# A change to a kernel

A Trainium2 kernel in raw Bass. Each change is traced through the code before it is run; then its result is given, and at the end why.

## The inputs

From the reference program:

~~~python
D_MODEL = 2048
BATCH = 1
SEQ = 256
DEPTH = 1
Q_BLOCK = 128
HEAD_WIDTH = 128
MLA_HEADS = (D_MODEL // 2) // HEAD_WIDTH
MLA_NOPE_DIM = 128
MLA_ROPE_DIM = 64
MLA_V_DIM = 128
MLA_QK_DIM = MLA_NOPE_DIM + MLA_ROPE_DIM
MLA_Q_RANK = 768
MLA_KV_RANK = 512
MLA_WIDTH = MLA_HEADS * MLA_V_DIM
FOX_HEADS = (D_MODEL // 2) // HEAD_WIDTH
FOX_HEAD_DIM = HEAD_WIDTH
FOX_WIDTH = FOX_HEADS * FOX_HEAD_DIM
D_MIX = MLA_WIDTH + FOX_WIDTH
ROPE_THETA = 10000.0
NORM_EPS = 1e-6
IN_SPLITS = (MLA_Q_RANK, MLA_KV_RANK, MLA_ROPE_DIM, MLA_WIDTH,
             FOX_WIDTH, FOX_WIDTH, FOX_WIDTH, FOX_HEADS, FOX_WIDTH)
D_IN = (MLA_Q_RANK + MLA_KV_RANK + MLA_ROPE_DIM + MLA_WIDTH
        + 4 * FOX_WIDTH + FOX_HEADS)
HEAD_DIM = 128
HEADS_PER_GROUP = 4
DILATED_GROUPS = ((128, 1), (512, 4), (2048, 16))
N_ATT_GROUPS = 3
N_ATT_HEADS = N_ATT_GROUPS * HEADS_PER_GROUP
ATT_WIDTH = N_ATT_HEADS * HEAD_DIM
ATT_OUT_WIDTH = HEADS_PER_GROUP * HEAD_DIM
ROPE_DIM = HEAD_DIM // 4
def setup_inputs(seed=0):
    out = dict(first_inputs(seed))
    for name, value in second_inputs(seed + 1).items():
        if name != "x":
            out[name + "_2"] = value
    return out
def setup_inputs(seed=0):
    import zlib
    import numpy as np
    out = dict(_drawn_inputs(seed))
    spreads = {}
    factors = {'g_q_latent': 8.0,
     'g_kv_latent': 5.775,
     'g_post': 3.767,
     'ffn1_norm_2': 3.575,
     'mix_norm_2': 2.919,
     'sg_ln_g_2': 6.772,
     'sg_ln_b_2': 30.933,
     'sg_b_2': 4.781,
     'ffn2_norm_2': 4.054,
     'b_forget': 57.032}
    for name, (base, spread) in spreads.items():
        noise = np.random.default_rng([zlib.crc32(name.encode()), seed]).standard_normal(out[name].shape)
        drawn = base * np.exp(spread * noise) if base else spread * noise
        out[name] = __import__('jax').numpy.asarray(drawn.astype(out[name].dtype))
    for name, factor in factors.items():
        out[name] = (out[name] * factor).astype(out[name].dtype)
    return out
~~~

## The kernel

This version passes the check below. Parts that the changes do not touch are left out, as marked.

~~~python
# ... lines 1 to 3 stand in the diff
from concourse import mybir
F32 = mybir.dt.float32
F32R = mybir.dt.float32r
I32 = mybir.dt.int32
ACT = mybir.ActivationFunctionType
ALU = mybir.AluOpType
AX = mybir.AxisListType
P = 128
D = 2048
SEQ = 256
HALVES = SEQ // P
W = 512
KD = D // P
CHUNKS = D // W
FF = 5632
KF = FF // P
FF_CHUNKS = FF // W
QUAD = 32
QUADS = P // QUAD
TURN = HALVES * W // QUADS
# ... lines 24 to 47 left out
TILES = 2
RING = 4
AHEAD = 3
G_D = KD // TILES
GAINS = {"pre": 0, "lat": 16, "ffn1": 26, "mix": 42, "ffn2": 58, "sg_b": 74}
# ... lines 53 to 59 left out
FOURS = 2
FOUR_PARTS = ("four_left", "four_right", "outer", "inner")
def four(k):
    return [(part, k) for part in FOUR_PARTS]
CHUNK_ORDER = ([("left", k) for k in range(2, 7)] + four(0) + [("left", 7), ("right", 2)] + four(1)
               + [("right", k) for k in range(3, G_D)])
# ... lines 66 to 94 stand in the diff
EX_MLA, EX_FOX, EX_PAIR = 0, [5 + 2 * c for c in range(4)], [6 + 2 * p for p in range(PAIRS)]
EX_LATE, EX_O = [13, 15, 17], [14, 16, 18]
EX_FFN1 = 19
EX_X1 = EX_FFN1 + FF_CHUNKS
# ... lines 99 to 124 left out
    rest, parts = 2 * math.pi, []
    for _ in range(4):
# ... lines 127 to 135 left out
def outer_tiles(m):
    left, right = load_index(m) % RING, load_index(m + 1) % RING
    blocks = (TILES * left, TILES * right + 1)
    if blocks[0] < blocks[1]:
        return slice(blocks[0], blocks[1] + 1, blocks[1] - blocks[0]), 0
    return slice(blocks[1], blocks[0] + 1, blocks[0] - blocks[1]), 1
class Place:
    def __init__(self):
        self.n = dict(group=0, unit=0, job=0, chunk=0, ready=0, score=0, value=0, turn=0, paired=0, sums=0, load=0, made=0)
        self.turn, self.adds = None, {}
    def target(self, what, more=0, times=1, ring=1):
        v = times * ((self.n[what] + more) // ring)
        if self.turn is not None and self.adds.get(what):
            v = v + self.turn * (times * self.adds[what] // ring)
        return v
# ... lines 151 to 159 left out
        self.turn, self.adds = None, {}
def build(nc, x, positions, w_in, w_uq, w_ukv, b_forget, w_out, g_post, ffn1_w_gate_2, ffn1_w_up_2,
# ... lines 162 to 164 left out
    with ctx:
# ... lines 166 to 171 left out
        xres, top = place_at("xres", [P, HALVES, D], F32, top)
        act_hi, top = place_at("act_hi", [P, KD, SEQ], F32R, top)
        act_lo, top = place_at("act_lo", [P, KD, SEQ], F32R, top)
        raw, top = place_at("raw", [P, RING, TILES, W], F32, top)
        whi, top = place_at("whi", [P, RING, TILES, W], F32R, top)
        wlo, top = place_at("wlo", [P, RING, TILES, W], F32R, top)
# ... lines 178 to 219 left out
        CHUNK = HALVES * W
# ... lines 221 to 232 left out
        h_hi, top = place_at("h_hi", [P, KF, SEQ], F32R, region)
        h_lo, top = place_at("h_lo", [P, KF, SEQ], F32R, top)
        g_sb, top = place_at("g_sb", [P, HALVES, W], F32, top)
        h_sb, top = place_at("h_sb", [P, HALVES, W], F32, top)
        h_turned, h_back = top, top + QUADS * TURN * 4
        h_turned, _ = place_at("h_turned", [P, CHUNK], F32, h_turned)
# ... lines 239 to 244 stand in the diff
        sg_hi, top = place_at("sg_hi", [P, SG_GROUPS, SEQ], F32R, region)
        sg_lo, top = place_at("sg_lo", [P, SG_GROUPS, SEQ], F32R, top)
# ... lines 247 to 272 left out
        mix_turned, _ = place_at("mix_turned", [P, CHUNK], F32, top_of_att + CHUNK * 4)
        turned_s, _ = place_at("turned_s", [P, CHUNK], F32, s2_at)
        back_s, _ = place_at("back_s", [P, CHUNK], F32, pt2_at)
# ... lines 276 to 281 left out
        first_rows, _ = place_at("first_rows", [P, CHUNK], F32, top_of_att)
# ... lines 283 to 289 left out
        tr = [ctx.enter_context(nc.psum_tensor(f"tr{i}", [P, W], F32)) for i in range(2)]
        s_ps = ctx.enter_context(nc.psum_tensor("s_ps", [P, W], F32))
        o_ps = ctx.enter_context(nc.psum_tensor("o_ps", [P, W], F32))
        q1, q5, q6, q7 = s_ps, o_ps, tr[0], tr[1]
# ... lines 294 to 296 left out
        hi_ready = sem("hi_ready")
        lo_ready = sem("lo_ready")
        group_used = sem("group_used")
        half_used = sem("half_used")
# ... lines 301 to 305 left out
        chunk_ready = sem("chunk_ready")
        chunk_split = sem("chunk_split")
        post_part, second_chunk = sem("post_part"), sem("second_chunk")
        nc_left, nc_landed = sem("nc_left"), sem("nc_landed")
        turned, turn_left, turn_landed = sem("turned"), sem("turn_left"), sem("turn_landed")
# ... lines 311 to 325 left out
        wsp_in, mfix_in, ln_in, gpost_in, gfinal_in = (sem("wsp_in"), sem("mfix_in"), sem("ln_in"),
                                                       sem("gpost_in"), sem("gfinal_in"))
# ... lines 328 to 333 left out
        four_summed, four_rounded, four_ready = sem("four_summed"), sem("four_rounded"), sem("four_ready")
        q1_copied, q_free, gate_ready, sum_step = sem("q1_copied"), sem("q_free"), sem("gate_ready"), sem("sum_step")
# ... lines 336 to 341 left out
        def _(sp):
            at = Place()
            def load(w, k, col, width=W, extra=None):
                n = load_index(at.n["group"])
                slot = n % RING
                if n >= RING:
                    before = place_of_load(n - RING, at.n["group"])
                    sp.wait_ge(lo_ready, at.target("group", before + 1 - at.n["group"]))
                rows = w[k * TILES * P:(k + 1) * TILES * P, :].rearrange("(t p) n -> p t n", p=P)
                main = width - (HEADS if extra is not None else 0)
                cols = slice(col, col + main) if isinstance(col, int) else bass.ds(col, main)
                sp.dma_start(raw[:, slot, :, 0:main], rows[:, :, cols]).then_inc(raw_in[slot], 16)
                if extra is not None:
                    sp.dma_start(raw[:, slot, :, main:width],
                                 rows[:, :, extra:extra + HEADS]).then_inc(raw_in[slot], 16)
                at.n["group"] += 1
            def unit(w, groups, col, width=W, extra=None):
                for k in range(groups):
                    load(w, k, col, width, extra)
                at.n["unit"] += 1
            def ffn(w_gate, w_up, w_down):
                unit(w_gate, G_D, 0)
                unit(w_up, G_D, 0)
                for i in at.loop(sp, FF_CHUNKS - 1, dict(group=CHUNK_GROUPS, unit=2)):
                    for kind, k in CHUNK_ORDER:
                        if kind in ("left", "four_left"):
                            load(w_gate, k, i * W + W)
                        elif kind in ("right", "four_right"):
                            load(w_up, k, i * W + W)
# ... lines 371 to 378 stand in the diff
                if half == 0:
                    load(w_in, 0, 0)
# ... lines 381 to 429 left out
        def _(pool):
# ... lines 431 to 472 left out
            pool.wait_ge(group_used, after_ffn1)
            squares = sg_w_2.rearrange("g (a i) (b j) -> b i (g a) j", i=QUAD, j=QUAD)
            for b in range(QUADS):
# ... lines 476 to 481 stand in the diff
                exchange(EX_MIX + i, mix_turned[:], mix_back[i])
# ... lines 483 to 485 left out
            for c in range(SG_W // W):
                cols = slice(c * W, (c + 1) * W)
                pool.wait_ge(ln_centred, c + 1)
                for half in range(HALVES):
                    nc.gpsimd.tensor_tensor(vs2[:, half, cols], vs2[:, half, cols], ln_g[:, cols],
                                            ALU.mult).then_inc(pool_step, 1)
                    n += 1
                    pool.wait_ge(pool_step, n)
                    nc.gpsimd.tensor_tensor(vs2[:, half, cols], vs2[:, half, cols], ln_b[:, cols],
                                            ALU.add).then_inc(ln_done, 1)
# ... lines 496 to 510 left out
        def _(pe):
            at = Place()
            at.n["post_hi"], chunks_split = POST_HI, [0]
            def groups(count, hi, lo, width=W, opening_from=None, between=None, ends_by_half=0):
# ... lines 515 to 552 left out
                for j in range(opens, count - ends_by_half):
# ... lines 554 to 559 left out
                    if opening_from == POST_OPENED and j % 2 == 0:
                        pe.wait_ge(chunk_split, chunks_split[0] + j // 2 + 1)
# ... lines 562 to 564 left out
                    pe.wait_ge(lo_ready, at.target("group", 1))
# ... lines 566 to 568 left out
                    last.then_inc(group_used, 1)
# ... lines 570 to 573 left out
                if ends_by_half:
                    last.then_inc(half_used, 1)
                for j in range(count - ends_by_half, count):
                    half_group(j, 1).then_inc(group_used, 1)
# ... lines 578 to 584 stand in the diff
                first_group = at.n["group"]
                def plain(pair, k):
                    return [(pair[:, half, :], hi[:, TILES * k + t, half * P:(half + 1) * P],
                             lo[:, TILES * k + t, half * P:(half + 1) * P], t)
                            for t in range(TILES) for half in range(HALVES)]
                def block(bank, half, tile, t):
# ... lines 591 to 597 stand in the diff
                    if kind == "right":
                        return plain(right, k)
# ... lines 600 to 603 left out
                    if kind == "outer":
                        t1 = outer_tiles(m - 2)[1]
# ... lines 606 to 620 stand in the diff
                        fresh = str(bank) not in opened_banks
                        opened_banks.append(str(bank))
                        nc.tensor.matmul(bank, left_hi, whi[:, slot, t, :], start=fresh, stop=False,
                                         skip_group_check=True)
# ... lines 625 to 627 left out
                    pe.wait_ge(lo_ready, at.target("group", 1))
                    for bank, left_hi, left_lo, t in terms:
                        last = nc.tensor.matmul(bank, left_hi, wlo[:, slot, t, :], start=False,
                                                stop=uses[str(bank)] == o and t == TILES - 1,
                                                skip_group_check=True)
# ... lines 633 to 638 stand in the diff
                bank = at.n["job"] % 2
# ... lines 640 to 645 left out
            def transpose_chunk(src, col=0, tiles=4, from_input=None):
                if from_input is None:
                    pe.wait_ge(chunk_ready, at.target("ready", 1))
# ... lines 649 to 659 left out
            def h_turns():
                at.n["chunk"] += 1
            def exchanged(chunks=1):
                at.n["ready"] += chunks
                at.n["chunk"] += chunks
# ... lines 665 to 675 left out
            def chunk_is_split():
                pe.wait_ge(chunk_split, at.target("chunk"))
# ... lines 678 to 857 left out
            def ffn(first_one):
# ... lines 859 to 866 left out
                for j in groups(G_D, act_hi, act_lo, opening_from=POST_OPENED if first_one else None,
# ... lines 868 to 871 left out
                    if not first_one and j == 3:
                        exchanged()
                        chunk_is_split()
                        transpose_chunk(xres, 3 * W)
                    if not first_one and j == 5:
# ... lines 877 to 899 stand in the diff
            for i in at.loop(pe, 4, dict(group=2 * G_D, unit=2)):
# ... lines 901 to 954 left out
        def _(act):
# ... lines 956 to 958 left out
            def split_hi(n):
                m = at.n["group"] + n
                if at.turn is None and m >= ALL_GROUPS:
# ... lines 962 to 971 stand in the diff
                    if at.turn is not None:
                        target = target + at.turn * (16 * at.adds.get("load", at.adds["group"]) // RING)
                    act.wait_ge(raw_in[place % RING], target)
# ... lines 975 to 981 stand in the diff
                for j in range(count):
                    if last_split or j < count - 1:
                        split_hi(AHEAD)
# ... lines 985 to 998 stand in the diff
                return acc[at.n["unit"] % 2], acc_free[at.n["unit"] % 2]
# ... lines 1000 to 1039 left out
            def turned_hi(hi, tile, back, gain=None):
                act.wait_ge(turn_landed, at.target("turn", 1, 16 * QUADS))
                at.n["turn"] += 1
                rows = back.rearrange("p (a h k i) -> p h k a i", a=QUADS, h=HALVES, k=4)
                if gain is None:
                    cols = slice(tile, tile + 4) if isinstance(tile, int) else bass.ds(tile, 4)
                    for half in range(HALVES):
                        nc.scalar.activation(
                            hi[:, cols, half * P:(half + 1) * P].rearrange("p k (a i) -> p k a i", a=QUADS),
                            rows[:, half], ACT.Copy).then_inc(tr_hi, 1)
                else:
                    for k in range(4):
                        last = nc.scalar.activation(
                            hi[:, tile + k, :].rearrange("p (h a i) -> p h a i", h=HALVES, a=QUADS), rows[:, :, k], ACT.Copy, scale=gains[:, gain + k:gain + k + 1])
                        if k % 2:
                            last.then_inc(tr_hi, 1)
                at.n["chunk"] += 1
# ... lines 1057 to 1217 left out
            for c in range(CHUNKS):
                for j in groups(G_D, last_split=c < CHUNKS - 1):
# ... lines 1220 to 1223 left out
                    if c == CHUNKS - 1:
                        if j == 2:
                            load_root_table()
                        if j == 4:
                            act.wait_ge(half_used, 1)
# ... lines 1229 to 1234 left out
                        if j == 7:
                            unit_ready()
# ... lines 1237 to 1242 stand in the diff
                    if first_one and j == 0:
                        for part in range(2):
# ... lines 1245 to 1251 left out
                    if j == 7:
                        norm_ready(norm)
# ... lines 1254 to 1265 stand in the diff
                            unit_ready()
                            nc.scalar.activation(g_sb[:, 0, :], q1[:], ACT.Copy).then_inc(q1_copied, 1)
                        if j == LEFT_DONE + 2:
                            act.wait_ge(acc_free[at.n["unit"] % 2], at.target("unit", 0, 2, 2) + 2)
                            for half in range(HALVES):
                                last = nc.scalar.activation(g_sb[:, half, :], g_sb[:, half, :], ACT.Silu,
# ... lines 1272 to 1288 stand in the diff
                    take_root("mix")
                if j == 7:
# ... lines 1291 to 1381 left out
            act.dma_start(out[P:2 * P, 2 * W:3 * W], xres[:, 1, 2 * W:3 * W]).then_inc(out_sent, 16)
        @block.vector
        def _(dve):
            at = Place()
            steps, rotated = [0], [0]
            def settled(instruction):
                steps[0] += 1
                instruction.then_inc(vector_step, 1)
                dve.wait_ge(vector_step, steps[0])
            def split_lo(n):
                m = at.n["group"] + n
                if at.turn is None and m >= ALL_GROUPS:
# ... lines 1394 to 1403 stand in the diff
                if sums_next:
                    inner_sums(m + 1)
            raw_blocks = raw[:].rearrange("p s t n -> p (s t) n")
            def raw_filled(m):
# ... lines 1408 to 1411 left out
                dve.wait_ge(raw_in[n % RING], target)
            def outer_sums(m):
                raw_filled(m)
                raw_filled(m + 1)
                dve.wait_ge(lo_ready, at.target("group", m - 1 - at.n["group"]))
                nc.vector.tensor_tensor(g_sb[:], raw_blocks[:, outer_tiles(m)[0], :],
                                        raw[:, load_index(m + 1) % RING, 0, :].unsqueeze(1).to_broadcast([P, TILES, W]),
# ... lines 1419 to 1425 stand in the diff
                nc.vector.tensor_tensor(h_sb[:, 1, :], h_sb[:, 0, :], raw[:, load_index(m) % RING, 1, :],
# ... lines 1427 to 1460 stand in the diff
                dve.wait_ge(sum_step, at.target("sums"))
            def fours_out():
                unit_ready()
                dve.wait_ge(q1_copied, at.target("paired", 1))
                sum_settled(nc.vector.tensor_tensor(h_sb[:, 1, :], q6[:], g_sb[:, 0, :], ALU.add))
                sum_settled(nc.vector.tensor_tensor(g_sb[:, 1, :], q7[:], h_sb[:, 1, :], ALU.add))
                sum_settled(nc.vector.tensor_tensor(h_sb[:, 0, :], q5[:], h_sb[:, 1, :], ALU.subtract))
                sum_settled(nc.vector.tensor_tensor(h_sb[:, 1, :], q5[:], g_sb[:, 1, :], ALU.subtract))
                dve.sem_inc(q_free, 1)
            def left_out():
                unit_ready()
                nc.vector.tensor_tensor(g_sb[:], acc[at.n["unit"] % 2][:], g_sb[:],
                                        ALU.add).then_inc(acc_free[at.n["unit"] % 2], 2)
            def groups(count, last_split=True):
                for j in range(count):
                    if last_split or j < count - 1:
                        split_lo(AHEAD)
                    at.n["group"] += 1
                    yield j
                at.n["unit"] += 1
            def unit_ready():
                dve.wait_ge(group_used, at.target("group"))
# ... lines 1483 to 1552 left out
            def turn_chunk(dest, source):
                turn_heads(dest, source.rearrange("p a (k d) -> p a k d", d=P))
# ... lines 1555 to 1682 left out
            def add_residual(c, factor):
                unit_ready()
                a, free = pair()
                cols = slice(c * W, (c + 1) * W)
                nc.vector.scalar_tensor_tensor(xres[:, :, cols], a[:], factor, xres[:, :, cols],
                                               ALU.mult, ALU.add).then_inc(free, 2)
                dve.wait_ge(free, at.target("unit", 0, 2, 2) + 2)
                for half in range(HALVES):
                    last = row_stats(stats, c, xres[:, half, cols], half)
                last.then_inc(chunk_ready, 1)
            def add_last_residual(c, factor, half):
                n = NORMS.index("final")
                for part in range(2):
                    cols = slice(part * (W // 2), (part + 1) * (W // 2))
                    own = slice(c * W + cols.start, c * W + cols.stop)
                    nc.vector.scalar_tensor_tensor(xres[:, half, own], acc[at.n["unit"] % 2][:, half, cols], factor,
                                                   xres[:, half, own], ALU.mult, ALU.add).then_inc(last_added, 1)
                dve.wait_ge(rows_squared, 2 * half + 3)
                nc.vector.scalar_tensor_tensor(ms[:, n, half:half + 1], ssq[:, 1, half:half + 1], 1.0 / D,
                                               ms[:, n, half:half + 1], ALU.mult, ALU.add).then_inc(ms_ready, 1)
# ... lines 1703 to 1977 left out
            def final_gain(c):
                cols = slice(c * W, (c + 1) * W)
                for half in range(HALVES):
                    last = nc.vector.tensor_tensor(xres[:, half, cols], xres[:, half, cols], gfinal[:, cols], ALU.mult)
                last.then_inc(final_gained, 1)
            def ffn(norm, first_one):
# ... lines 1984 to 2005 left out
                def gated():
# ... lines 2007 to 2015 left out
                    nc.vector.transpose(h_turned[:].rearrange("p (q m i) -> p m q i", q=QUADS, i=QUAD),
                                        h_sb[:].rearrange("p h (k q j) -> p (h k) q j", q=QUADS, j=QUAD)
                                        ).then_inc(turned, 1)
                def paired_gated():
                    unit_ready()
                    right = (at.n["unit"] + 1) % 2
                    for half in range(HALVES):
                        nc.vector.tensor_tensor(h_sb[:, half, :], acc[right][:, half, :], h_sb[:, half, :],
                                                ALU.add).then_inc(acc_free[right], 1)
                    dve.wait_ge(acc_free[right], at.target("unit", 1, 2, 2) + 2)
                    dve.wait_ge(gate_ready, at.target("paired", 1))
                    for half in range(HALVES):
                        last = nc.vector.scalar_tensor_tensor(h_sb[:, half, :], h_sb[:, half, :], scaled(norm, half),
                                                              g_sb[:, half, :], ALU.mult, ALU.mult)
                    sum_settled(last)
                    nc.vector.transpose(h_turned[:].rearrange("p (q m i) -> p m q i", q=QUADS, i=QUAD),
                                        h_sb[:].rearrange("p h (k q j) -> p (h k) q j", q=QUADS, j=QUAD)
# ... lines 2033 to 2046 stand in the diff
                            left_out()
                        if j == TURNED_AT:
                            turned_lo(h_hi, h_lo, i * 4, h_back[:])
# ... lines 2050 to 2077 stand in the diff
            def heads_out(c):
                cols = slice(c * W, (c + 1) * W)
# ... lines 2080 to 2087 left out
                        for i in range(4)])
                dve.wait_ge(rope_ready, rotated[0])
# ... lines 2090 to 2095 stand in the diff
                    mean_square("mix", stats, 4, EPS_RMS)
                    row_scale("mix")
# ... lines 2098 to 2274 left out
    mix = np.zeros((P, 832), f)
    for i, d in enumerate(DILATIONS):
        before = (s >= t) if d == 1 else ((t - s) % d == 0)
# ... lines 2278 to 2301 left out
        args.append(nc.dram_tensor(name, a.shape, mybir.dt.from_np(a.dtype), kind="ExternalInput").ap())
# ... lines 2303 to 2306 left out
~~~

## The check

Each version is built for the chip and then run in the instruction-level simulator with its race detector on. The run must end, and the outputs must be finite and agree with the reference within bounds. A version can fail by a data race, a semaphore race, a deadlock, NaN or inf, wrong values, a read of memory that it has not written, or a refusal by the build. The simulator fills memory that was never written with NaN and refuses most reads of bytes that still belong to an earlier tile. The race detector takes semaphore waits and drains, with what follows from them, as order. Queue order serves between TensorE's matmuls and transposes, except in the row-tile case below; on another engine it does not order a compute instruction's write after an earlier compute instruction's read, whatever the distance. It also counts as data races, when nothing orders them, two engines on one PSUM bank and 32-partition quadrant, reads included; two matmuls from different row tiles of one tiling mode into one bank and quadrant; and two Pool instructions in which different Q7 cores both read or both write the same 16 partitions, the cores being counted from each operand's start partition. A wait on an engine's compute instruction covers its earlier compute instructions. Most reads of SBUF or PSUM bytes last written under another tensor's name are refused, padding included.

## Change 1, to the kernel above

~~~diff
--- before.py
+++ after.py
@@ -1,3 +1,4 @@
+import itertools
 import math
 from contextlib import ExitStack
 import concourse.bass as bass
@@ -66,29 +67,36 @@
 CHUNK_GROUPS = len(CHUNK_ORDER)
 SUMS_PER_CHUNK = FOURS + 4 + 1
 LAST_FOUR = max(o for o, (kind, _) in enumerate(CHUNK_ORDER) if kind == "inner")
-RIGHT_FIRST = min(o for o, (kind, _) in enumerate(CHUNK_ORDER) if kind in ("right", "four_right"))
 TURNED_AT = len(CHUNK_ORDER) - 4
 LEFT_DONE = max(o for o, (kind, _) in enumerate(CHUNK_ORDER) if kind in ("left", "inner"))
-FFN_GROUPS = 2 * G_D + (FF_CHUNKS - 1) * CHUNK_GROUPS + CHUNKS * KF // TILES
+DOWN_PAIRS = KF // TILES
+DOWN_FOURS = 6
+DOWN_ORDER = ([("left", k) for k in range(6, 12)] + [("right", k) for k in range(6, 12)] + four(0))
+for _k in range(1, DOWN_FOURS):
+    DOWN_ORDER += [("left", 11 + _k), ("right", 11 + _k)] + four(_k)
+DOWN_ORDER += [("left", k) for k in range(17, DOWN_PAIRS)] + [("right", k) for k in range(17, DOWN_PAIRS)]
+DOWN_GROUPS = len(DOWN_ORDER)
+DOWN_LAST_FOUR = max(o for o, (kind, _) in enumerate(DOWN_ORDER) if kind == "inner")
+DOWN_LEFT_DONE = max(o for o, (kind, _) in enumerate(DOWN_ORDER) if kind in ("left", "inner"))
+LAST_CHUNK = min(o for o, (kind, k) in enumerate(DOWN_ORDER) if k >= DOWN_PAIRS - 2)
+FFN_GROUPS = 2 * G_D + (FF_CHUNKS - 1) * CHUNK_GROUPS + 2 * DOWN_GROUPS
 MIXER_GROUPS = 15 * G_D + CHUNKS * (2 * G_D + 2 + 6) + CHUNKS * G_D
 FFN_AT = [FIRST_GROUPS + CHUNKS * G_D]
 FFN_AT.append(FFN_AT[0] + FFN_GROUPS + MIXER_GROUPS)
 ALL_GROUPS = FFN_AT[1] + FFN_GROUPS
-FOUR_AT = [o for o, (kind, _) in enumerate(CHUNK_ORDER) if kind == "four_left"]
-LOOPS = [at + 2 * G_D for at in FFN_AT]
-KIND = {at + o: kind for at in LOOPS for o, (kind, _) in enumerate(CHUNK_ORDER)}
+DOWN_AT = [at + 2 * G_D + (FF_CHUNKS - 1) * CHUNK_GROUPS for at in FFN_AT]
+FFN_KINDS = (["left"] * (2 * G_D) + [kind for kind, _ in CHUNK_ORDER] * (FF_CHUNKS - 1)
+             + [kind for kind, _ in DOWN_ORDER] * 2)
+KINDS = ["left"] * FFN_AT[0] + FFN_KINDS + ["left"] * MIXER_GROUPS + FFN_KINDS
 CHUNK_LOADS = sum(kind not in ("outer", "inner") for kind, _ in CHUNK_ORDER)
+LOADS_BEFORE = list(itertools.accumulate((kind not in ("outer", "inner") for kind in KINDS), initial=0))
+def kind_of(m):
+    return KINDS[m] if m < ALL_GROUPS else None
 def load_index(m):
-    n = m
-    for at in LOOPS:
-        if m >= at:
-            chunks, o = divmod(min(m - at, (FF_CHUNKS - 1) * CHUNK_GROUPS), CHUNK_GROUPS)
-            n -= chunks * (CHUNK_GROUPS - CHUNK_LOADS)
-            n -= sum(kind in ("outer", "inner") for kind, _ in CHUNK_ORDER[:o])
-    return n
+    return LOADS_BEFORE[m]
 def place_of_load(n, below):
     m = below - 1
-    while KIND.get(m) in ("outer", "inner") or load_index(m) != n:
+    while kind_of(m) in ("outer", "inner") or load_index(m) != n:
         m -= 1
     return m
 PAIRS = HEADS // 2
@@ -239,6 +247,10 @@
         h_back, _ = place_at("h_back", [P, CHUNK], F32, h_back)
         four_hi, four_lo = (h[:, KF - 4 * FOURS // TILES:KF, :].rearrange("p k n -> p (k n)").rearrange(
             "p (q i n) -> p q i n", q=FOURS, i=4) for h in (h_hi, h_lo))
+        down_hi, down_lo = (a[:, KD - 2 * DOWN_FOURS:KD, :].rearrange("p k n -> p (k n)").rearrange(
+            "p (q i n) -> p q i n", q=DOWN_FOURS, i=4) for a in (act_hi, act_lo))
+        down_raw = h_sb[:].rearrange("p h n -> p (h n)").rearrange("p (q i n) -> p q i n", q=TILES, i=4)
+        down_x = g_sb[:].rearrange("p h n -> p (h n)").rearrange("p (k n) -> p k n", n=SEQ)
         gfinal, top = place_at("gfinal", [P, D], F32, top)
         four_raw = h_turned[:].rearrange("p (q i n) -> p q i n", q=FOURS, i=4)
         four_x = h_sb[:].rearrange("p h n -> p (h n)").rearrange("p (k n) -> p k n", n=SEQ)
@@ -371,8 +383,15 @@
                         else:
                             at.n["group"] += 1
                     at.n["unit"] += 2
-                for c in range(CHUNKS):
-                    unit(w_down, KF // TILES, c * W)
+                for c in (0, 2):
+                    for kind, k in DOWN_ORDER:
+                        if kind in ("left", "four_left"):
+                            load(w_down, k, c * W)
+                        elif kind in ("right", "four_right"):
+                            load(w_down, k, c * W + W)
+                        else:
+                            at.n["group"] += 1
+                    at.n["unit"] += 2
             sp.dma_start(fix[:, 0:P], fixed[:, 0:P]).then_inc(ident_in, 16)
             for half in range(HALVES):
                 sp.dma_start(xres[:, half, 0:W], x[half * P:(half + 1) * P, 0:W]).then_inc(x_half[half], 16)
@@ -476,6 +495,7 @@
                 pool.dma_start(wsp_raw[b * QUAD:(b + 1) * QUAD, :].rearrange("p (m j) -> p m j", j=QUAD),
                                squares[b]).then_inc(wsp_in, 16)
             pool.dma_start(mfix[:], mix_fixed).then_inc(mfix_in, 16)
+            pool.wait_ge(chunk_split, 4 + 3 + 4 + 4 + FF_CHUNKS + 3)
             pool.dma_start(ln_g, sg_ln_g_2[:, :].partition_broadcast(P)).then_inc(ln_in, 16)
             pool.dma_start(ln_b, sg_ln_b_2[:, :].partition_broadcast(P)).then_inc(ln_in, 16)
             for i in range(6):
@@ -578,7 +598,7 @@
                     at.n["group"] += 1
                     yield j
                 at.n["unit"] += 1
-            def paired(hi, lo):
+            def paired(order, hi, lo, comb_hi, comb_lo, ends_by_half=0):
                 left, right = acc[at.n["unit"] % 2], acc[(at.n["unit"] + 1) % 2]
                 pe.wait_ge(acc_free[at.n["unit"] % 2], at.target("unit", 0, 2, 2))
                 pe.wait_ge(chunk_split, at.target("chunk"))
@@ -591,7 +611,7 @@
                     tok = slice(half * P, (half + 1) * P)
                     return bank, hi[:, tile, tok], lo[:, tile, tok], t
                 def combined(bank, k, i, t):
-                    return bank, four_hi[:, k, i, :], four_lo[:, k, i, :], t
+                    return bank, comb_hi[:, k, i, :], comb_lo[:, k, i, :], t
                 def products(kind, k, m):
                     if kind == "left":
                         return plain(left, k)
@@ -606,15 +626,16 @@
                         return [combined(q5[:], k, 1, t1), combined(q7[:], k, 3, 1 - t1)]
                     return [combined(q6[:], k, 2, 0), block(left[:, 1, :], 1, 2 * k + 1, 1)]
                 opened_banks, uses = [], {}
-                for o, (kind, k) in enumerate(CHUNK_ORDER):
+                for o, (kind, k) in enumerate(order):
                     for bank, _, _, _ in products(kind, k, first_group + o):
                         uses[str(bank)] = o
-                for o, (kind, k) in enumerate(CHUNK_ORDER):
+                right_first = min(o for o, (kind, _) in enumerate(order) if kind in ("right", "four_right"))
+                for o, (kind, k) in enumerate(order[:len(order) - ends_by_half]):
                     slot = at.n["group"] % RING
                     terms = products(kind, k, at.n["group"])
                     if kind == "four_left" and k == 0:
                         pe.wait_ge(q_free, at.target("paired", 1))
-                    if o == RIGHT_FIRST:
+                    if o == right_first:
                         pe.wait_ge(acc_free[(at.n["unit"] + 1) % 2], at.target("unit", 1, 2, 2))
                     pe.wait_ge(hi_ready, at.target("group", 1))
                     for bank, left_hi, left_lo, t in terms:
@@ -633,6 +654,29 @@
                     last.then_inc(group_used, 1)
                     at.n["group"] += 1
                     yield o
+                def right_half(ahead, k, half):
+                    slot = (at.n["group"] + ahead) % RING
+                    terms = plain(right, k)[half::HALVES]
+                    pe.wait_ge(hi_ready, at.target("group", ahead + 1))
+                    for bank, left_hi, left_lo, t in terms:
+                        nc.tensor.matmul(bank, left_hi, whi[:, slot, t, :], start=False, stop=False,
+                                         skip_group_check=True)
+                    for bank, left_hi, left_lo, t in terms:
+                        nc.tensor.matmul(bank, left_lo, whi[:, slot, t, :], start=False, stop=False,
+                                         skip_group_check=True)
+                    pe.wait_ge(lo_ready, at.target("group", ahead + 1))
+                    for bank, left_hi, left_lo, t in terms:
+                        last = nc.tensor.matmul(bank, left_hi, wlo[:, slot, t, :], start=False,
+                                                stop=k == order[-1][1] and t == TILES - 1, skip_group_check=True)
+                    return last
+                if ends_by_half:
+                    for ahead, (_, k) in enumerate(order[-ends_by_half:]):
+                        last = right_half(ahead, k, 0)
+                    last.then_inc(half_used, 1)
+                    for o in range(len(order) - ends_by_half, len(order)):
+                        right_half(0, order[o][1], 1).then_inc(group_used, 1)
+                        at.n["group"] += 1
+                        yield o
                 at.n["unit"] += 2
                 at.n["paired"] += 1
             def job(blocks):
@@ -877,23 +921,27 @@
                         chunk_is_split()
                 for j in groups(G_D, act_hi, act_lo):
                     pass
-                pe.wait_ge(four_ready, 1 if first_one else 2)
+                pe.wait_ge(four_ready, 1 if first_one else 2 + DOWN_FOURS // 2)
                 for i in at.loop(pe, FF_CHUNKS - 1, dict(group=CHUNK_GROUPS, unit=2, chunk=1, paired=1)):
-                    for j in paired(act_hi, act_lo):
+                    for j in paired(CHUNK_ORDER, act_hi, act_lo, four_hi, four_lo):
                         if j == 3:
                             h_turns()
-                for c in range(CHUNKS):
-                    for j in groups(KF // TILES, h_hi, h_lo, ends_by_half=4 if not first_one and c == CHUNKS - 1 else 0):
-                        if j == 3:
-                            if c == 0:
-                                h_turns()
-                            elif first_one:
-                                exchanged()
-                        if c == 0 and j == KF // TILES - 3:
+                for c in (0, 2):
+                    for j in paired(DOWN_ORDER, h_hi, h_lo, down_hi, down_lo,
+                                    ends_by_half=4 if not first_one and c else 0):
+                        if c == 0 and j == 3:
+                            h_turns()
+                        if c == 0 and j == 11:
+                            pe.wait_ge(four_ready, (1 if first_one else 2 + DOWN_FOURS // 2) + DOWN_FOURS // 2)
+                        if c == 0 and j == LAST_CHUNK - 1:
                             chunk_is_split()
+                if first_one:
+                    exchanged(2)
             ffn(True)
             for j in groups(G_D, act_hi, act_lo):
                 if j == 3:
+                    exchanged()
+                    chunk_is_split()
                     transpose_chunk(xres, 3 * W)
                 if j == 5:
                     chunk_is_split()
@@ -962,10 +1010,10 @@
                     return
                 width = LAT2 if LAT2_FIRST <= m < LAT2_END else W
                 slot = m % RING
-                if KIND.get(m) in ("outer", "inner"):
+                if kind_of(m) in ("outer", "inner"):
                     at.n["made"] += 1
                     act.wait_ge(sums_made, at.target("made"))
-                    source = g_sb if KIND[m] == "outer" else h_sb
+                    source = g_sb if kind_of(m) == "outer" else h_sb
                 else:
                     place = load_index(m)
                     target = raw_target(place)
@@ -975,7 +1023,7 @@
                     source = raw[:, place % RING, :, :]
                 if m >= RING:
                     act.wait_ge(group_used, at.target("group", n + 1 - RING))
-                tiles = slice(1, 2) if KIND.get(m) == "four_right" else slice(0, TILES)
+                tiles = slice(1, 2) if kind_of(m) == "four_right" else slice(0, TILES)
                 nc.scalar.activation(whi[:, slot, tiles, 0:width], source[:, tiles, 0:width],
                                      ACT.Copy).then_inc(hi_ready, 1)
             def groups(count, last_split=True):
@@ -985,14 +1033,14 @@
                     at.n["group"] += 1
                     yield j
                 at.n["unit"] += 1
-            def paired():
-                for j in range(CHUNK_GROUPS):
+            def paired(order):
+                for j in range(len(order)):
                     split_hi(AHEAD)
                     at.n["group"] += 1
                     yield j
                 at.n["unit"] += 2
                 at.n["paired"] += 1
-                at.n["load"] += CHUNK_LOADS
+                at.n["load"] += sum(kind not in ("outer", "inner") for kind, _ in order)
             def unit_ready():
                 act.wait_ge(group_used, at.target("group"))
             def pair():
@@ -1237,6 +1285,11 @@
                             sum_of_squares(0, 1, gate_tmp[:, 1, :], pair()[0][:, 1, :])
                             root_of_rows("post", 1, 0, 2)
             split_hi(AHEAD - 1)
+            rounded = [0]
+            def round_four(dest, source):
+                rounded[0] += 1
+                act.wait_ge(four_summed, rounded[0])
+                nc.scalar.activation(dest, source, ACT.Copy).then_inc(four_rounded, 1)
             def ffn(norm, first_one):
                 gain = GAINS[norm]
                 for j in groups(G_D):
@@ -1254,12 +1307,11 @@
                         activate(g_sb, ACT.Silu, norm)
                 for j in groups(G_D):
                     if j == 2:
-                        act.wait_ge(four_summed, 1 if first_one else 2)
-                        nc.scalar.activation(four_hi, four_raw, ACT.Copy).then_inc(four_rounded, 1)
+                        round_four(four_hi, four_raw)
                 at.n["turn"] = EX_FFN1 if first_one else EX_FFN2
                 for i in at.loop(act, FF_CHUNKS - 1, dict(group=CHUNK_GROUPS, unit=2, chunk=1, turn=1, paired=1,
                                                           load=CHUNK_LOADS, made=2 * FOURS)):
-                    for j in paired():
+                    for j in paired(CHUNK_ORDER):
                         if j == TURNED_AT:
                             turned_hi(h_hi, i * 4, h_back[:])
                         if j == LAST_FOUR:
@@ -1272,17 +1324,28 @@
                                                             scale=scaled(norm, half))
                             last.then_inc(gate_ready, 1)
                 next_gain = GAINS["mix"]
-                for c in range(CHUNKS):
-                    for j in groups(KF // TILES):
-                        if c == 0 and j == 5:
+                for c in (0, 2):
+                    for j in paired(DOWN_ORDER):
+                        if c == 0 and j in (1, 3, 5):
+                            if j == 1:
+                                act.wait_ge(group_used, DOWN_AT[0 if first_one else 1])
+                            round_four(down_hi[:, j - 1:j + 1], down_raw)
+                        if c == 0 and j == 8:
                             turned_hi(h_hi, KF - 4, h_back[:])
-                        if j == 8 and c and first_one:
-                            turned_hi(act_hi, 4 * (c - 1), h_back[:], next_gain + 4 * (c - 1))
+                        if first_one and c and j in (4, DOWN_LAST_FOUR + 2):
+                            done = 0 if j == 4 else 1
+                            turned_hi(act_hi, 4 * done, h_back[:], next_gain + 4 * done)
                             at.n["ready"] += 1
-                        if not first_one and c == CHUNKS - 1 and j == 4:
+                        if j == DOWN_LAST_FOUR:
+                            unit_ready()
+                            nc.scalar.activation(g_sb[:, 0, :], q1[:], ACT.Copy).then_inc(q1_copied, 1)
+                        if not first_one and c and j == DOWN_LEFT_DONE + 1:
                             load_root_table()
             ffn("ffn1", True)
             for j in groups(G_D):
+                if j == 1:
+                    turned_hi(act_hi, 8, h_back[:], GAINS["mix"] + 8)
+                    at.n["ready"] += 1
                 if j == 3:
                     chunk_hi(act_hi, 12, GAINS["mix"] + 12)
                 if j == 6:
@@ -1394,10 +1457,10 @@
                     return
                 width = LAT2 if LAT2_FIRST <= m < LAT2_END else W
                 slot = m % RING
-                sums_next = KIND.get(m + 1) == "four_left"
+                sums_next = kind_of(m + 1) == "four_left"
                 if sums_next:
                     outer_sums(m + 1)
-                tiles = slice(1, 2) if KIND.get(m) == "four_right" else slice(0, TILES)
+                tiles = slice(1, 2) if kind_of(m) == "four_right" else slice(0, TILES)
                 dve.wait_ge(hi_ready, at.target("group", n + 1))
                 nc.vector.tensor_tensor(wlo[:, slot, tiles, 0:width], split_source(m)[:, tiles, 0:width],
                                         whi[:, slot, tiles, 0:width].bitcast(F32), ALU.subtract).then_inc(lo_ready, 1)
@@ -1419,7 +1482,8 @@
                                         ALU.add).then_inc(sums_made, 1)
                 at.n["made"] += 1
             def inner_sums(m):
-                dve.wait_ge(turned, at.target("turn", 1))
+                if at.turn is not None:
+                    dve.wait_ge(turned, at.target("turn", 1))
                 dve.wait_ge(sums_made, at.target("made"))
                 sum_settled(nc.vector.tensor_tensor(h_sb[:, 0, :], g_sb[:, outer_tiles(m)[1], :],
                                                     raw[:, load_index(m + 1) % RING, 1, :], ALU.add))
@@ -1427,34 +1491,34 @@
                                         ALU.add).then_inc(sums_made, 1)
                 at.n["made"] += 1
             def split_source(m):
-                if KIND.get(m) in ("outer", "inner"):
-                    return g_sb if KIND[m] == "outer" else h_sb
+                if kind_of(m) in ("outer", "inner"):
+                    return g_sb if kind_of(m) == "outer" else h_sb
                 return raw[:, load_index(m) % RING, :, :]
-            def paired():
-                for j in range(CHUNK_GROUPS):
+            def paired(order):
+                for j in range(len(order)):
                     split_lo(AHEAD)
                     at.n["group"] += 1
                     yield j
                 at.n["unit"] += 2
                 at.n["paired"] += 1
-                at.n["load"] += CHUNK_LOADS
-            def combine_activations(n):
-                dve.wait_ge(chunk_split, at.n["chunk"])
-                settled(nc.vector.tensor_tensor(four_x, act_hi[:, 0:2 * FOURS, :].bitcast(F32),
-                                                act_lo[:, 0:2 * FOURS, :].bitcast(F32), ALU.add))
-                a = four_x.rearrange("p (q t) n -> p q t n", t=TILES)
+                at.n["load"] += sum(kind not in ("outer", "inner") for kind, _ in order)
+            summed = [0]
+            def combine(hi, lo, x, combined):
+                settled(nc.vector.tensor_tensor(x, hi.bitcast(F32), lo.bitcast(F32), ALU.add))
+                a = x.rearrange("p (q t) n -> p q t n", t=TILES)
                 a11, a12 = a[:, :, 0, 0:P], a[:, :, 1, 0:P]
                 a21, a22 = a[:, :, 0, P:2 * P], a[:, :, 1, P:2 * P]
-                c3, c5, c6, c7 = (four_raw[:, :, i, :] for i in range(4))
+                c3, c5, c6, c7 = (combined[:, :, i, :] for i in range(4))
                 settled(nc.vector.tensor_tensor(c5, a21, a22, ALU.subtract))
                 nc.vector.tensor_tensor(c7, a11, a21, ALU.subtract)
                 settled(nc.vector.tensor_tensor(c6, c5, a11, ALU.subtract))
                 nc.vector.tensor_tensor(c3, a12, c6, ALU.add).then_inc(four_summed, 1)
-                dve.wait_ge(four_rounded, n)
-                nc.vector.tensor_tensor(four_lo, four_raw, four_hi.bitcast(F32),
+                summed[0] += 1
+            def combined_lo(dest_hi, dest_lo, combined):
+                dve.wait_ge(four_rounded, summed[0])
+                nc.vector.tensor_tensor(dest_lo, combined, dest_hi.bitcast(F32),
                                         ALU.subtract).then_inc(four_ready, 1)
-                if n == 1:
-                    dve.sem_inc(q_free, 1)
+                dve.wait_ge(four_ready, summed[0])
             def sum_settled(instruction):
                 at.n["sums"] += 1
                 instruction.then_inc(sum_step, 1)
@@ -2033,14 +2097,18 @@
                                         ).then_inc(turned, 1)
                 for j in groups(G_D):
                     if j == 1:
-                        combine_activations(1 if first_one else 2)
+                        dve.wait_ge(chunk_split, at.n["chunk"])
+                        combine(act_hi[:, 0:2 * FOURS, :], act_lo[:, 0:2 * FOURS, :], four_x, four_raw)
+                        combined_lo(four_hi, four_lo, four_raw)
+                        if first_one:
+                            dve.sem_inc(q_free, 1)
                     if j == 7:
                         gated()
                 at.n["turn"] = EX_FFN1 if first_one else EX_FFN2
                 for i in at.loop(dve, FF_CHUNKS - 1, dict(group=CHUNK_GROUPS, unit=2, chunk=1, chunk_job=2, turn=1,
                                                           paired=1, sums=SUMS_PER_CHUNK, load=CHUNK_LOADS,
                                                           made=2 * FOURS)):
-                    for j in paired():
+                    for j in paired(CHUNK_ORDER):
                         if j == LAST_FOUR:
                             fours_out()
                         if j == LEFT_DONE:
@@ -2050,28 +2118,56 @@
                         if j == CHUNK_GROUPS - 1:
                             paired_gated()
                 next_gain = GAINS["mix"]
-                for c in range(CHUNKS):
-                    for j in groups(KF // TILES):
-                        if not first_one and c == CHUNKS - 1 and j == 2:
+                def residual_out(c):
+                    at.n["unit"] += c % 2
+                    add_residual(c, 0.5)
+                    at.n["unit"] -= c % 2
+                    if not first_one:
+                        if c == 0:
+                            dve.wait_ge(gfinal_in, 16)
+                        dve.wait_ge(chunk_ready, at.n["ready"] + c + 1)
+                        final_gain(c)
+                def turn_out(c):
+                    if c:
+                        dve.wait_ge(turn_left, 16 * (EX_X1 + c))
+                    turn_chunk(h_turned[:], xres[:, :, c * W:(c + 1) * W])
+                def fours_added(c):
+                    for parts, cols in ((g_sb, slice(c * W, (c + 1) * W)), (h_sb, slice((c + 1) * W, (c + 2) * W))):
+                        last = nc.vector.scalar_tensor_tensor(xres[:, :, cols], parts[:], 0.5, xres[:, :, cols],
+                                                              ALU.mult, ALU.add)
+                    sum_settled(last)
+                for c in (0, 2):
+                    for j in paired(DOWN_ORDER):
+                        if c == 0 and j in (0, 2, 4):
+                            if j == 0:
+                                dve.wait_ge(turned, at.n["turn"] + 1)
+                            combine(h_hi[:, 2 * j:2 * j + 4, :], h_lo[:, 2 * j:2 * j + 4, :], down_x, down_raw)
+                        if c == 0 and j in (1, 3, 5):
+                            combined_lo(down_hi[:, j - 1:j + 1], down_lo[:, j - 1:j + 1], down_raw)
+                        if c == 0 and j == 8:
+                            turned_lo(h_hi, h_lo, KF - 4, h_back[:])
+                        if first_one and c and j in (4, DOWN_LAST_FOUR + 2):
+                            done = 0 if j == 4 else 1
+                            turned_lo(act_hi, act_lo, 4 * done, h_back[:], next_gain + 4 * done)
+                            at.n["ready"] += 1
+                            if not done:
+                                turn_out(1)
+                        if j == DOWN_LAST_FOUR:
+                            fours_out()
+                            fours_added(c)
+                        if j == DOWN_LEFT_DONE:
+                            residual_out(c)
+                            if first_one:
+                                turn_out(c)
+                        if not first_one and c and j == DOWN_LEFT_DONE + 1:
                             first_chunks("final", stats)
-                        if c == 0 and j == 5:
-                            turned_lo(h_hi, h_lo, KF - 4, h_back[:])
-                        if j == 8 and c and first_one:
-                            turned_lo(act_hi, act_lo, 4 * (c - 1), h_back[:], next_gain + 4 * (c - 1))
-                            at.n["ready"] += 1
-                        if j == KF // TILES - 1:
-                            if not first_one and c == CHUNKS - 1:
-                                dve.wait_ge(half_used, 2)
-                                add_last_residual(c, 0.5, 0)
-                            else:
-                                add_residual(c, 0.5)
-                                if first_one and c < CHUNKS - 1:
-                                    turn_chunk(h_turned[:], xres[:, :, c * W:(c + 1) * W])
-                                if not first_one:
-                                    if c == 0:
-                                        dve.wait_ge(gfinal_in, 16)
-                                    dve.wait_ge(chunk_ready, at.n["ready"] + c + 1)
-                                    final_gain(c)
+                        if j == DOWN_GROUPS - 1 and (first_one or not c):
+                            residual_out(c + 1)
+                at.n["unit"] -= 1
+                if not first_one:
+                    dve.wait_ge(half_used, 2)
+                    add_last_residual(3, 0.5, 0)
+                at.n["unit"] += 1
             ffn("ffn1", True)
             mix_cos = mfix[:, 768:800].rearrange("p (h d) -> p h d", h=HALVES)
             mix_sin = mfix[:, 800:832].rearrange("p (h d) -> p h d", h=HALVES)
@@ -2090,6 +2186,9 @@
                 dve.wait_ge(turn_left, 16 * (EX_MIX + c))
                 turn_heads(mix_turned[:], rows)
             for j in groups(G_D):
+                if j == 1:
+                    turned_lo(act_hi, act_lo, 8, h_back[:], GAINS["mix"] + 8)
+                    at.n["ready"] += 1
                 if j == 3:
                     chunk_lo(act_hi, act_lo, 12, GAINS["mix"] + 12)
                 if j == 6:
~~~

### Trace

1. Hunks in order.
- Constants: `DOWN_ORDER` for the down projection, flat `KINDS`, `LOADS_BEFORE` and `kind_of` replacing `KIND` and `LOOPS`.
- Views: `down_hi`/`down_lo` on `act_hi`/`act_lo` tiles 4..15, `down_raw` on `h_sb`, `down_x` on `g_sb`.
- SP: w_down loads in paired order.
- Pool: an added `chunk_split` wait before the `ln_g` load.
- PE: `paired` takes an order and gains `right_half`; FFN and mixer waits move.
- ACT: `kind_of`, `paired(order)`, `round_four`, moved `turned_hi`.
- DVE: `combine`, `combined_lo`, `residual_out`, `turn_out`, `fours_added`, moved `turned_lo`.

2. Order by hand. KF = 44 gives 22 pairs. Positions 0..5 are left 6..11, 6..11 right 6..11, 12..15 four(0). Five blocks of six fill 16..45, left 17..21 is 46..50, right 17..21 is 51..55. So `DOWN_GROUPS` = 56, `DOWN_LAST_FOUR` = 45, `DOWN_LEFT_DONE` = 50. The first position with k >= 20 is 49, so `LAST_CHUNK` = 49. Every k from 6 to 21 appears in both columns. That leaves fours 0..5 as pairs 0..5, tiles 0..11; the `combine` slices, `2*j:2*j+4` for j = 0, 2, 4, are tiles 0..11, which agrees.

3. Ring indices. A DOWN pass has 44 loads and 56 groups, both multiples of RING = 4. The loop body has 20 groups and 16 loads. Does lookahead in the loop's last trip misread kinds? At j = 17..19, m reaches first-trip places +20..+22, which KINDS calls left; DOWN's first three are left too, and m+1 = +23 is also left in both. Consistent. After the loop `at.n["group"]` is absolute, and `LOADS_BEFORE` has ALL_GROUPS+1 entries.

4. Can `outer_sums` block on a load that needs DVE itself? At `split_lo` of place 17 (right 12), it awaits loads 18 and 19. Load 19's slot was last used four loads earlier: loads back are 18, 17, 16, then four_right of four(0) at 13. Its lo was issued already, so SP's `lo_ready` wait is met. No cycle.

5. Scratch at c = 0. DVE at j = 0 runs `dve.wait_ge(turned, at.n["turn"] + 1)`, so the transpose has finished reading `h_sb`; `g_sb` was last read by the product closed with `sum_settled(last)`. `combine` then writes `g_sb` and `h_sb`. Is the write by the next `combine` after the earlier reads? `c3` carries `four_summed`; ACT waits on it, `combined_lo` waits `four_rounded`, and ends with `dve.wait_ge(four_ready, summed[0])`. All earlier DVE reads are covered.
The `h_lo` read needs DVE's old writes: PE waited `chunk_split`, its `group_used` gated ACT's split, whose `hi_ready` DVE awaited. The path closes.

6. `down_hi` overwrites `act_hi` tiles 4..15, which gate/up matmuls read until the loop ends. ACT at j = 1 waits `group_used` at `DOWN_AT`, all groups before DOWN. `down_lo` follows through `four_rounded`. PE's read follows the wait at j == 11: four_ready 1+3 = 4 first, 5+3 = 8 in the second FFN; the loop start there asks 2+3 = 5. DVE makes 1+3 per FFN: 4, then 5, then 8. Equal.

7. `turned_hi(h_hi, KF - 4)` at j = 8 overwrites `four_hi` in tiles 40..43. ACT's split at j = 8 waited groups through DOWN 7, so the loop's reads are done. PE consumes pair 20 at place 49, after `chunk_is_split` at j = 48, with `h_turns` at j = 3 having raised the target.

8. Four sums outside the loop. `inner_sums` skips `turned` when `at.turn` is None. Who could still read `h_sb`? Step 5's combine already waited `turned`, and `combined_lo` is settled by j = 5; the first sums come at j = 8. At c = 2 the last readers are `fours_added`, closed by `sum_settled(last)`. Between consecutive fours, `dve.wait_ge(lo_ready, ...)` covers DVE, and ACT's reads through `hi_ready`.

9. At j = 45 ACT waits `group_used` base+46, copies q1 into `g_sb[:, 0, :]`, and DVE awaits `q1_copied`. Splits are then issued through place 48, so PE can reach 45. `fours_added` puts g parts in column c and h parts in c+1, the pairing `left_out` and `paired_gated` give to left and right. The factor 0.5 matches `add_residual(c, 0.5)`, so the sums add linearly.

10. Accumulators. At j = 50 `residual_out(0)` waits group base+51 and reads left while PE fills the other acc tensor, distinct banks. For c+1 the unit is raised by one, so `pair()` gives right, and `acc_free` asks 2*((u+1)//2)+2, which matches the PE's `more = 1` target. The next pass waits both frees. PSUM q banks: q_free starts at 1 and each `fours_out` adds one, while PE asks paired+1. The later transposes into `tr` follow DVE splits issued after `fours_out`.

11. Exchanges, first FFN. `turn_out(0)` at j = 50 has no `turn_left` wait; is `h_turned` still leaving? `turned_lo` at j = 8 followed `turn_landed` of the last hidden chunk via ACT, which follows departure. `turn_out(1)` and `(2)` wait 16*(EX_X1+1) and 16*(EX_X1+2). `h_back` reuse: each `turn_out` comes after the previous `turned_lo`, so Pool's `turned` increment carries that order.
Chunk 1's `turned_hi` at j = 47 writes act tiles 4..7, once `down_hi` q = 0, 1: ACT's split at j = 47 waited base+47 groups, past place 45.

12. Mixer entry. `exchanged(2)` asks for x1 chunks 0 and 1; PE groups 0..3 read tiles 0..7. After j = 3 it asks for the third chunk before group 4 reads tile 8. ACT and DVE turn chunk 2 at j = 1, neither needing later PE work. Chunk 3 then transposes after its own `chunk_ready`.
Chunk 2 is now read from `h_back` after the FFN's last group, so Pool's `after_ffn1` no longer covers it. The new wait, 4+3+4+4+11+3 = 29, guards `ln_g` and `ln_b`. Whether `wsp_raw` or `mfix` share those bytes stands in left-out lines, as do the exchange waits.

13. Second FFN end. `order[-4:]` is right 18..21. Half 0 needs hi_ready to 56; ACT's last split waits group_used base+52, which PE has given before the halves. Four distinct slots, no cycle. `half_used` reaches 2. DVE lowers the unit to base+1, so `add_last_residual(3, 0.5, 0)` reads right, then restores base+2. `first_chunks` follows the chunk 2 statistics, whose `chunk_ready` wait sits in `residual_out`.
`gfinal` overlaps `h_turned` and `h_back`; the load's wait is left out, but DVE needs it only at place 50, well after the read at j = 8.

14. Weighing. No printed line yields a fault. New operands are fp32 or float32r tensor ops in SBUF, or one PSUM input, on legal engines, and no buffer grows. The riskiest access is the delayed `h_back` read of x1 chunk 2, guarded by the Pool wait on `chunk_split`. The residual doubt is the unseen placement of `wsp_raw` and `mfix`, where a race would appear. The forecast is a pass.

Verdict before the run: it passes the check (chance of passing: 75 in 100).

### Result

The version deadlocked.

~~~text
DeadlockException: Deadlock detected!
simulate(): machine quiescent with 15 timeline(s) still parked — deadlock:
  Core 0: DVE waits for ACT, ACT waits for DVE.
  The program has branches, so an instruction said to be still to come may never run.
  Core 0: DVE is stuck at I-16480 (TensorScalarPtr, kernel.py:2092): gate_ready (Sem177) is 11 and must be >= 13. ACT I-13176 (Activation, kernel.py:1323) adds 1 on each pass of its loop, and ACT is stuck in that loop at I-13076.
  Core 0: ACT is stuck at I-13076 (RegisterAlu, just before kernel.py:1027): sums_made (Sem179) is 68 and must be >= 69. DVE I-16314 (TensorTensor, kernel.py:1480) adds 1 on each pass of its loop, and DVE is stuck in that loop at I-16480; 27 more instructions would add to it.
  Core 0: SP is stuck at I-16996 (FusedRegOps, just before kernel.py:365): lo_ready (
~~~

## Why change 1 failed

Another version passed the same check. Against the failing version:

~~~diff
--- before.py
+++ after.py
@@ -149,7 +149,7 @@
     return slice(blocks[1], blocks[0] + 1, blocks[0] - blocks[1]), 1
 class Place:
     def __init__(self):
-        self.n = dict(group=0, unit=0, job=0, chunk=0, ready=0, score=0, value=0, turn=0, paired=0, sums=0, load=0, made=0)
+        self.n = dict(group=0, unit=0, job=0, chunk=0, ready=0, score=0, value=0, turn=0, paired=0, sums=0, load=0, made=0, gated=0)
         self.turn, self.adds = None, {}
     def target(self, what, more=0, times=1, ring=1):
         v = times * ((self.n[what] + more) // ring)
@@ -2087,7 +2087,8 @@
                         nc.vector.tensor_tensor(h_sb[:, half, :], acc[right][:, half, :], h_sb[:, half, :],
                                                 ALU.add).then_inc(acc_free[right], 1)
                     dve.wait_ge(acc_free[right], at.target("unit", 1, 2, 2) + 2)
-                    dve.wait_ge(gate_ready, at.target("paired", 1))
+                    dve.wait_ge(gate_ready, at.target("gated", 1))
+                    at.n["gated"] += 1
                     for half in range(HALVES):
                         last = nc.vector.scalar_tensor_tensor(h_sb[:, half, :], h_sb[:, half, :], scaled(norm, half),
                                                               g_sb[:, half, :], ALU.mult, ALU.mult)
@@ -2106,7 +2107,7 @@
                         gated()
                 at.n["turn"] = EX_FFN1 if first_one else EX_FFN2
                 for i in at.loop(dve, FF_CHUNKS - 1, dict(group=CHUNK_GROUPS, unit=2, chunk=1, chunk_job=2, turn=1,
-                                                          paired=1, sums=SUMS_PER_CHUNK, load=CHUNK_LOADS,
+                                                          paired=1, sums=SUMS_PER_CHUNK, load=CHUNK_LOADS, gated=1,
                                                           made=2 * FOURS)):
                     for j in paired(CHUNK_ORDER):
                         if j == LAST_FOUR:
~~~

The cause is a counter that lost its meaning. DVE's `paired_gated` waits with `dve.wait_ge(gate_ready, at.target("paired", 1))`. ACT raises `gate_ready` once per trip of the hidden-chunk loop, `FF_CHUNKS - 1` = 10 times per FFN. The two down passes never raise it. The change runs those passes through `paired(DOWN_ORDER)`, which ends in `at.n["paired"] += 1`, so `paired` leaves the first FFN at 10 + 2 = 12 and `gate_ready` at 10.

On the second FFN's first trip ACT raises the semaphore to 11, while DVE demands 12 + 1 = 13: the message's figures. DVE parks before making the next trip's sums. `sums_made` is 40 + 24 + 4 = 68, ACT wants 69, and SP is starved of `lo_ready`.

In the earlier code only the loop advanced `paired`, so the second FFN asked for 11.

The repair cures it. It adds a `gated` count, raises it in `paired_gated`, gives the loop `gated=1` and waits on that count. `q_free` and `q1_copied` do advance in the down passes and keep `paired`.

The rule comes from the code: a wait's target must not exceed what the passes that increment its semaphore can add. A chip would hang too, though that is not run; the Trainium skill's hang page names unsatisfiable semaphore waits as a cause.

The trace in hindsight. No step evaluated the `gate_ready` target. Step 10 recounted `q_free` against `paired`, where both sides do advance once per `paired` pass, and stopped there. Step 9 named `paired_gated` only for its column pairing, and step 5 relied on its closing `sum_settled(last)` without asking whether its waits could be met.

The increment `last.then_inc(gate_ready, 1)` is printed inside ACT's `paired(CHUNK_ORDER)` loop, the down loop has no such line, and the generator's `at.n["paired"] += 1` is printed too. Carrying the counts into the second FFN gives 13 against 11 before any run. Step 6 made that carry for `four_ready`, not here.

Step 11 is also wrong in "Pool's `turned` increment": the printed transposes, `nc.vector.transpose(...)` with `.then_inc(turned, 1)`, are DVE's. Step 14's "No printed line yields a fault" falls to the printed `gate_ready` wait, not to step 11's slip.

To carry over. When a helper that advances a shared counter is reused for new passes, list every wait whose target uses that counter and check that each new pass also increments that wait's semaphore. Recompute the targets at the next use after the new passes, here the second FFN's first trip.
